# A change to a kernel

A Trainium2 kernel in Tile. Each change is traced through the code before it is run; then its result is given, and at the end why.

## The inputs

From the reference program:

~~~python
D_MODEL = 1024
BATCH = 1
SEQ = 1024
DEPTH = 1
D_MIX = D_MODEL
D_MLSTM = D_MIX // 2
N_MLSTM_HEADS = 4
MLSTM_HEAD_DIM = D_MLSTM // N_MLSTM_HEADS
D_NA = D_MIX - D_MLSTM
N_NA_HEADS = 8
NA_HEAD_DIM = D_NA // N_NA_HEADS
GRID_W = 64
WIN_H_MAX = 8
WIN_W = 16
CHUNK = 128
CONV_W = 3
N_GATE = 4 * N_MLSTM_HEADS
D_FF = 4 * D_MODEL
D_PLE = 256
RMS_EPS = 1e-6
SPLITS = (D_MLSTM, D_MLSTM, D_MLSTM, D_MLSTM, N_GATE, D_NA, D_NA, D_NA)
D_IN_PROJ = sum(SPLITS)
kernel_name = "hybrid_mlstm_natten_block"
_first_inputs = setup_inputs
_narrow_inputs = setup_inputs
~~~

The reference program's inputs, by name, type and shape:

~~~text
x: float32 [1, 1024, 1024]
p: float32 [1, 1, 1024, 256]
norm1_g: float32 [1, 1024]
w_in: float32 [1, 1024, 3600]
conv_w: float32 [1, 3, 1024]
conv_b: float32 [1, 1024]
gate_b: float32 [1, 16]
mlstm_norm_g: float32 [1, 4, 128]
q_norm_g: float32 [1, 8, 64]
k_norm_g: float32 [1, 8, 64]
rpb: float32 [1, 8, 15, 31]
w_out: float32 [1, 1024, 1024]
norm2_g: float32 [1, 1024]
w_ff1: float32 [1, 1024, 4096]
w_ff2: float32 [1, 4096, 1024]
ple_norm_g: float32 [1, 1024]
w_ple_gate: float32 [1, 1024, 1024]
w_ple_up: float32 [1, 256, 1024]
~~~

## The kernel

This version passes the check below. Parts that the changes do not touch are left out, as marked.

~~~python
import numpy as np
import concourse.bacc as _bacc
import concourse.bass as bass
import concourse.tile as tile
from concourse import mybir
from concourse._compat import with_exitstack
from concourse.bass_utils import run_bass_kernel_spmd
F32 = mybir.dt.float32
F32R = mybir.dt.float32r
AF = mybir.ActivationFunctionType
ALU = mybir.AluOpType
PSUM = bass.MemoryType.PSUM
DRAM = bass.MemoryType.DRAM
P = 128
T = 1024
D = 1024
KT = 8
NFILL = 1
NB0 = 3
LAG = 3
FINI = 2
TBJ = (0, 2, 4, 6)
MKEEP = 1
GMC = (0, 2, 3, 4, 5)
FF = 4096
NEG = -1.0e30
EPS = 1e-6
KC0 = (0, 8, 24, 40)
KW = (24, 32, 32, 24)
V_G1, V_G2, V_G3, V_CW, V_CB, V_QG, V_KG = 0, 8, 16, 24, 48, 56, 60
NVEC = 64
C_ID, C_TF, C_TB, C_MF, C_MB, C_BLK, C_CM = 0, 128, 256, 384, 512, 640, 768
NCON = 768 + sum(KW)
@with_exitstack
def tile_block(ctx, tc, xT, pT, w_in, w_out, w_ff1, w_ff2, w_gate, w_up, vecs, gate_b, ng, rpbp, con,
               outT, dbg=None):
    nc = tc.nc
    dbg = dbg or {}
    V, S, G, TE = nc.vector, nc.scalar, nc.gpsimd, nc.tensor
    def dump(name, ap):
        if name in dbg:
            nc.sync.dma_start(dbg[name], ap)
    cp = ctx.enter_context(tc.tile_pool(name="cp", bufs=1))
    big = ctx.enter_context(tc.tile_pool(name="big", bufs=1))
    wp_ctx = tc.tile_pool(name="wp", bufs=2)
    wp = wp_ctx.__enter__()
    dr = ctx.enter_context(tc.tile_pool(name="dr", bufs=1, space=DRAM))
    pmm = ctx.enter_context(tc.tile_pool(name="pmm", bufs=3, space=PSUM))
    def utile(name):
        return big.tile([P, T], F32R, tag="u", bufs=16, name=name)
    def utile32(name):
        return big.tile([P, T], F32, tag="u", bufs=16, name=name)
    def htile(name):
        return big.tile([P, T], F32, tag="h", bufs=8, name=name)
    def mmps(name):
        return pmm.tile([P, 512], F32, tag="mm", name=name)
    vec = cp.tile([P, NVEC], F32, name="vec")
    x_raw = {}
    def vcol(off, j):
        return vec[:, off + j : off + j + 1]
    cn = cp.tile([P, NCON], F32, name="cn")
    ident = cn[:, C_ID : C_ID + P]
    blk = cn[:, C_BLK : C_BLK + P]
    ones = cp.tile([P, P], F32, name="ones")
    V.memset(ones, 1.0)
    epsc = cp.tile([P, 1], F32, name="epsc")
    V.memset(epsc, EPS)
    mhalf = cp.tile([P, 64], F32, name="mhalf")
    V.memset(mhalf, -0.5)
    qgs = cp.tile([P, 4], F32, name="qgs")
    Rb = cp.tile([P, T], F32, name="Rb")
    vd = dr.tile([T, 512], F32, name="vd")
    ogd = dr.tile([T, 512], F32, name="ogd")
    nvd = dr.tile([T, 512], F32, name="nvd")
    qnd = [dr.tile([P, T], F32, name=f"qnd{t}") for t in range(8)]
    upd = [dr.tile([P, T], F32, name=f"upd{e}") for e in range(8)]
    mqd = [dr.tile([P, T], F32, name=f"mqd{t}") for t in range(8)]
    zd = [dr.tile([P, FF // 256, T], F32, name=f"zd{i}") for i in range(3)]
    zd.append(dr.tile([P, FF // 256, 512], F32, name="zd3"))
    Md = dr.tile([P, P], F32, name="Md")
    rnd = [dr.tile([16, P], F32, name=f"rnd{t}") for t in range(8)]
    tabI = [dr.tile([P, 15 * KW[cb]], F32, name=f"tabI{cb}") for cb in range(4)]
    tabU = [dr.tile([P, 15 * KW[cb]], F32, name=f"tabU{cb}") for cb in range(4)]
    last_lo = [None]
    def split(pool, raw, n, tag, name, bufs=None, act_hi=True, lo_eng=None):
        hi = pool.tile([P, n], F32R, tag=tag + "h", name=name + "h", bufs=bufs)
        lo = pool.tile([P, n], F32R, tag=tag + "l", name=name + "l", bufs=bufs)
        if act_hi:
            S.activation(hi, raw, AF.Copy)
        else:
            V.tensor_copy(hi, raw)
        last_lo[0] = (lo_eng or V).tensor_tensor(lo, raw, hi.bitcast(F32), op=ALU.subtract).ins
        return hi, lo
    def load_w(src, kt, n, name, pool=None, tag="w", act_hi=True):
        pool = pool or wp
        raw = pool.tile([P, kt * n], F32, tag=tag + "r", name=name + "r", bufs=3)
        nc.sync.dma_start(raw.rearrange("p (k n) -> p k n", n=n), src)
        hi, lo = split(pool, raw, kt * n, tag, name, act_hi=act_hi)
        v = lambda t: t.rearrange("p (k n) -> p k n", n=n)
        return v(hi), v(lo)
    def wview(w, k0, k1, c0, c1):
        return w[k0 * P : k1 * P, c0:c1].rearrange("(k p) n -> p k n", p=P)
    def passes(ahi, alo, bhi, blo):
        return ((ahi, bhi), (ahi, blo), (alo, bhi))
    def sumsq_to_rstd(acc, cols, name):
        n = len(cols)
        ps = mmps(name + "ps")
        for i in range(n):
            TE.matmul(ps[:, i : i + 1], acc[:, i * P : (i + 1) * P], ones[:, 0:1], start=True, stop=True)
        ms = cp.tile([P, KT], F32, tag="ms", name=name + "ms", bufs=2)
        V.tensor_scalar(ms[:, :n], ps[:, :n], 1.0 / D, EPS, op0=ALU.mult, op1=ALU.add)
        rs = cp.tile([P, KT], F32, tag="rs", name=name + "rs", bufs=2)
        G.tensor_tensor(rs[:, :n], ms[:, :n], mhalf[:, :n], op=ALU.pow)
        return rs
    def bcast_rstd(rs, cols, name, ps_=None):
        for i0 in range(0, len(cols), 4):
            pr = (ps_ or mmps)(f"{name}R{i0}")
            for i in range(i0, i0 + 4):
                TE.matmul(pr[:, (i - i0) * P : (i - i0 + 1) * P], rs[:, i : i + 1].broadcast_to([P, P]), ident,
                          start=True, stop=True)
            S.activation(Rb[:, cols[i0] * P : (cols[i0] + 4) * P], pr, AF.Copy)
    def sw_blocks(j, h1, h2, g1, g2, ta, tb, alloc, B, own):
        def block(nm, src, g):
            hi, lo = alloc(nm, j)
            if g is None:
                S.activation(hi, src, AF.Copy)
                V.tensor_tensor(lo, src, hi.bitcast(F32), op=ALU.subtract)
            else:
                S.activation(hi, src, AF.Copy, scale=g)
                V.scalar_tensor_tensor(lo, src, g, hi.bitcast(F32), op0=ALU.mult, op1=ALU.subtract)
            B[nm, j] = hi, lo
        b11, b12, b21, b22 = h1[:, 0:512], h1[:, 512:], h2[:, 0:512], h2[:, 512:]
        d1, t3, t2, t4 = ta[:, 0:512], ta[:, 512:], tb[:, 0:512], tb[:, 512:]
        if own:
            block("11", b11, g1)
            block("21", b21, g2)
        S.activation(t3, b12, AF.Copy, scale=g1)
        V.scalar_tensor_tensor(t3, b22, g2, t3, op0=ALU.mult, op1=ALU.subtract)
        V.scalar_tensor_tensor(t2, b11, g1, t3, op0=ALU.mult, op1=ALU.add)
        if own:
            block("22", b22, g2)
        block("t2", t2, None)
        G.tensor_tensor(d1, b12, b11, op=ALU.subtract)
        block("t3", t3, None)
        block("t1", d1, g1)
        V.scalar_tensor_tensor(t4, b21, g2, t2, op0=ALU.mult, op1=ALU.subtract)
        block("t4", t4, None)
    def sw_prep(nm, srcs, s1, E_):
        raw = []
        for f in range(2):
            r = wp.tile([P, T], F32, tag="wr", name=f"{nm}_{f}r", bufs=3)
            nc.sync.dma_start(r.rearrange("p (k n) -> p k n", n=P), srcs[f])
            raw.append(r)
        a11, a12, a21, a22 = raw[0][:, 0:512], raw[0][:, 512:], raw[1][:, 0:512], raw[1][:, 512:]
        w = {}
        def put(t_, n, names, x_):
            hi, lo = split(wp, t_, n, "w", f"{nm}_{x_}")
            v = lambda y_: y_.rearrange("p (s k n) -> p s k n", k=4, n=P)
            for i, y_ in enumerate(names):
                w[y_] = v(hi)[:, i], v(lo)[:, i]
        put(raw[0], T, ("11", "12"), "a")
        E_.tensor_tensor(s1, a21, a22, op=ALU.add)
        E_.tensor_tensor(a21, a11, a21, op=ALU.subtract)
        E_.tensor_tensor(a11, s1, a11, op=ALU.subtract)
        E_.tensor_tensor(a12, a12, a11, op=ALU.subtract)
        put(raw[0], T, ("s2", "s4"), "b")
        put(raw[1], T, ("s3", "22"), "c")
        w["ins"] = last_lo[0]
        put(s1, 512, ("s1",), "d")
        return w
    def sw_prods(nm, w, B, z, part, ps_):
        def prod(an, bn):
            ps = ps_(f"{nm}_{an}_{bn}")
            for j in range(4):
                for i, (x_, y_) in enumerate(passes(w[an][0][:, j], w[an][1][:, j], *B[bn, j])):
                    TE.matmul(ps, x_, y_, start=j == 0 and i == 0, stop=j == 3 and i == 2)
            return ps
        add = lambda o, a, b: V.tensor_tensor(o, a, b, op=ALU.add)
        c11, c12, c21, u2 = z[0][:, 0:512], z[0][:, 512:], z[1][:, 0:512], z[1][:, 512:]
        if part == 0:
            S.activation(u2, prod("11", "11"), AF.Copy)
            add(c11, u2, prod("12", "21"))
            add(u2, u2, prod("s2", "t2"))
        else:
            add(c12, u2, prod("s4", "22"))
            add(u2, u2, prod("s3", "t3"))
            add(c21, u2, prod("22", "t4"))
            p5 = prod("s1", "t1")
            add(c12, c12, p5)
            add(u2, u2, p5)
    nps = [0]
    def ps_mix(pool, tag):
        def ps_(name):
            nps[0] += 1
            return mmps(name) if nps[0] % 8 in (5, 6, 7) else pool.tile([P, 512], F32, tag=tag, name=name)
        return ps_
    uhi, ulo = [], []
    gates = cp.tile([P, KT, 16], F32, name="gates")
    gk = {n: cp.tile([P, 64], F32, name=n) for n in ("aa", "MP", "wpv", "wj", "enm")}
    pj_ctx = tc.tile_pool(name="pj", bufs=2)
    pj = pj_ctx.__enter__()
    ngb = pj.tile([P, 512], F32, name="ngb", bufs=1)
    gbb = pj.tile([P, 16], F32, name="gbb", bufs=1)
    m0p_ctx = tc.tile_pool(name="m0p", bufs=5, space=PSUM)
    m0p = m0p_ctx.__enter__()
    def tok_proj(c0, nm, evac, steps=None):
        ws = [load_w(wview(w_in, k, k + 4, c0, c0 + 256), 4, 256, f"{nm}_{k}") for k in (0, 4)]
        return (steps or tok_steps)(ws, nm, evac)
    def tok_steps(ws, nm, evac):
        for j in range(KT):
            js = slice(j * P, (j + 1) * P)
            ps = mmps(f"{nm}p{j}")
            for k in range(KT):
                wh, wl = ws[k // 4]
                for i, (a, b) in enumerate(passes(uhi[k][:, js], ulo[k][:, js], wh[:, k % 4], wl[:, k % 4])):
                    TE.matmul(ps[:, :256], a, b, start=k == 0 and i == 0, stop=k == KT - 1 and i == 2)
            t_ = pj.tile([P, 256], F32, tag="B", name=f"{nm}t{j}", bufs=3)
            evac(t_, ps[:, :256], j)
            yield
    def tok_halves(ws, nm, evac):
        pss = [(mmps(f"{nm}p{j}") if j > 4 else m0p.tile([P, 512], F32, tag="m0", name=f"{nm}p{j}"))[:, :256] for j in range(KT)]
        for k in range(KT):
            wh, wl = ws[k // 4]
            for j in range(KT):
                js = slice(j * P, (j + 1) * P)
                ps = pss[j]
                for i, (a, b) in enumerate(passes(uhi[k][:, js], ulo[k][:, js], wh[:, k % 4], wl[:, k % 4])):
                    TE.matmul(ps, a, b, start=k == 0 and i == 0, stop=k == KT - 1 and i == 2)
                if k == KT - 1:
                    evac(pj.tile([P, 256], F32, tag="B", name=f"{nm}t{j}", bufs=3), ps, j)
            yield
    def proj_o(q, steps=None):
        cs = slice(q * 256, (q + 1) * 256)
        def evac(t_, ps, j):
            S.activation(t_, ps, AF.Sigmoid, scale=rs1[:, j : j + 1])
            V.tensor_tensor(t_, t_, ngb[:, cs], op=ALU.mult)
            nc.sync.dma_start(ogd[j * P : (j + 1) * P, cs], t_)
        return tok_proj(1536 + q * 256, f"o{q}", evac, steps)
    def proj_nv(q):
        def evac(t_, ps, j):
            S.activation(t_, ps, AF.Copy, scale=rs1[:, j : j + 1])
            nc.sync.dma_start(nvd[j * P : (j + 1) * P, q * 256 : (q + 1) * 256], t_)
        return tok_proj(3088 + q * 256, f"nv{q}", evac)
    with tc.tile_pool(name="m0", bufs=2) as m0:
        acc = wp.tile([P, T], F32, tag="wl", name="acc")
        def tm_weights(g, interleave=None):
            n = 256 + 16 * (g == 0)
            hi = m0.tile([P, KT, n], F32R, tag="tmh", name=f"tm{g}h")
            lo = m0.tile([P, KT, n], F32R, tag="tml", name=f"tm{g}l")
            def put(ks, cs, raw):
                S.activation(hi[:, ks, cs], raw, AF.Copy)
                V.tensor_tensor(lo[:, ks, cs], raw, hi[:, ks, cs].bitcast(F32), op=ALU.subtract)
            for k in range(0, KT, 2):
                raw = wp.tile([P, 2, 256], F32, tag="wr", name=f"tm{g}r{k}", bufs=3)
# ... lines 255 to 259 left out
                if k == 0 and g == 0:
                    raw = wp.tile([P, KT, 16], F32, tag="wr", name="tmgr", bufs=3)
# ... lines 262 to 264 left out
        def load_x(k):
            xr = wp.tile([P, T], F32, tag="wh", name=f"xr{k}")
# ... lines 267 to 272 left out
            else:
                sq = wp.tile([P, T], F32, tag="wl", name=f"sq{k}")
                S.activation(sq, xr, AF.Square)
                (V if k % 3 == 0 else G).tensor_tensor(acc, acc, sq, op=ALU.add)
            uhi.append(h)
            ulo.append(l)
        pu = {}
        uph = m0.tile([P, 2, T], F32R, tag="tmh", name="uph")
        upl = m0.tile([P, 2, T], F32R, tag="tml", name="upl")
        for k in range(2):
            prw, urw = (wp.tile([P, T], F32, tag="wr", name=f"{nm}raw{k}", bufs=3) for nm in "pu")
            ph = m0.tile([P, T], F32R, tag="uph", name=f"p{k}h")
            pl = m0.tile([P, T], F32R, tag="upl", name=f"p{k}l")
# ... lines 286 to 295 left out
        for e in range(8):
            up = htile(f"up{e}")
            es = slice(e * P, (e + 1) * P)
            for hf in range(2):
                hs = slice(hf * 512, (hf + 1) * 512)
                ps = m0p.tile([P, 512], F32, tag="m0", name=f"up{e}_{hf}")
                for k in range(2):
                    (wh, wl), (ph, pl) = pu["u", k], pu["p", k]
                    for i, (a, b) in enumerate(passes(wh[:, es], wl[:, es], ph[:, hs], pl[:, hs])):
                        TE.matmul(ps, a, b, start=k == 0 and i == 0, stop=k == 1 and i == 2)
                S.activation(up[:, hs], ps, AF.Copy)
            ups.append(up)
        g0w = tm_weights(0, interleave=load_x)
        for e in range(8):
            nc.gpsimd.dma_start(upd[e], ups[e])
        nc.sync.dma_start(cn, con)
        nc.sync.dma_start(ngb, ng.broadcast_to([P, 512]))
        nc.sync.dma_start(gbb, gate_b.broadcast_to([P, 16]))
        tus = [htile(f"tus{i}") for i in range(2)]
        for t_ in tus:
# ... lines 316 to 318 left out
        def tm_mm(ps, n, k, w, j, first, last):
            js = slice(j * P, (j + 1) * P)
            for i, (a, b) in enumerate(passes(uhi[k][:, js], ulo[k][:, js], w[0][:, k], w[1][:, k])):
                TE.matmul(ps[:, :n], a, b, start=first and i == 0, stop=last and i == 2)
        def tm_evac(g, j, ps):
            r = rs1[:, j : j + 1]
            S.activation(vt[j][:, g * 256 : g * 256 + 256], ps[:, 0:256], AF.Copy, scale=r)
            if g == 0:
                V.scalar_tensor_tensor(gates[:, j, :], ps[:, 256:272], r, gbb, op0=ALU.mult, op1=ALU.add)
            else:
                nc.scalar.dma_start(vd[j * P : (j + 1) * P, :], vt[j])
        def tables(cb):
# ... lines 331 to 334 left out
            for h in range(8):
                src = bass.AP(rpbp.tensor, rpbp.offset + h * 15 * 47 + c_off, [[1, 16], [47, 15], [1, kw]])
                nc.scalar.dma_start(tu[h * 16 : (h + 1) * 16], src)
            V.tensor_tensor(tu, tu, cn[:, None, co : co + kw].broadcast_to([P, 15, kw]), op=ALU.add)
            nc.gpsimd.dma_start(tabU[cb], tu.rearrange("p a b -> p (a b)"))
            V.memset(tu[:, 0:3], NEG)
            V.memset(tu[:, 11:15], NEG)
            nc.gpsimd.dma_start(tabI[cb], tu.rearrange("p a b -> p (a b)"))
        pss = [m0p.tile([P, 512], F32, tag="m0", name=f"tmp0_{j}") for j in range(5)]
        pss += [mmps(f"tmp0_{j}") for j in (5, 6)]
        for k in range(KT):
            for j in range(7):
                tm_mm(pss[j], 272, k, g0w, j, k == 0, k == KT - 1)
        rs1 = sumsq_to_rstd(acc, range(KT), "n1")
        pss.append(mmps("tmp0_7"))
        for k in range(KT):
            tm_mm(pss[7], 272, k, g0w, 7, k == 0, k == KT - 1)
        g1w = tm_weights(1)
        for j in range(8):
            tm_evac(0, j, pss[j])
        bcast_rstd(rs1, range(KT), "n1", lambda n_: m0p.tile([P, 512], F32, tag="m0", name=n_))
        o0 = proj_o(0, tok_halves)
        for j in range(KT):
            ps = m0p.tile([P, 512], F32, tag="m0", name=f"tmp1_{j}")
            for k in range(KT):
                tm_mm(ps, 256, k, g1w, j, k == 0, k == KT - 1)
            tm_evac(1, j, ps)
            if j in TBJ:
                tables(TBJ.index(j))
        dump("rs1", rs1)
        dump("gates", gates)
    def run(it, n=None):
        for i, _ in enumerate(it):
            if n is not None and i == n - 1:
                return
    qk_m, na, B1 = {}, {}, {}
    with tc.tile_pool(name="pq", bufs=1) as pq:
        psq = ps_mix(m0p, "m0")
        def t_alloc(nm, j):
            t_ = pq.tile([P, 2, 512], F32R, tag="b", bufs=16, name=f"u{nm}_{j}")
            return t_[:, 0], t_[:, 1]
        def t_blocks(j):
            xs = []
            for s in range(2):
                k = j + 4 * s
                xs.append(htile(f"x{k}"))
                nc.sync.dma_start(xs[s], xT[k * P : (k + 1) * P, :])
                for h_ in range(2):
                    hs = slice(h_ * 512, (h_ + 1) * 512)
                    B1[f"{s + 1}{h_ + 1}", j] = uhi[k][:, hs], ulo[k][:, hs]
            sw_blocks(j, xs[0], xs[1], vcol(V_G1, j), vcol(V_G1, j + 4), htile(f"ta{j}"), htile(f"tb{j}"), t_alloc, B1, False)
        def qk_prep(c):
            pr, na_ = c // 2, c % 2
            cols = [(2064 if na_ else 0) + 512 * i + pr * P for i in range(2)]
            s1 = pq.tile([P, 512], F32, tag="s1", name=f"s1q_{c}")
            return sw_prep(f"wq{c}", [wview(w_in, 0, 8, c0, c0 + P) for c0 in cols], s1, V if c == 0 else G)
        def finish_m(h, z):
            for isk in range(2):
                t, r = 2 * h + isk, z[isk]
                G.tensor_tensor(r, r, Rb, op=ALU.mult)
                ct = isk * 4 + h
                y = htile(f"mqk{t}")
                S.activation(y, r, AF.Identity, scale=vcol(V_CW, ct * 3 + 1), bias=vcol(V_CB, ct))
                V.scalar_tensor_tensor(y[:, 1:T], r[:, 0 : T - 1], vcol(V_CW, ct * 3), y[:, 1:T], op0=ALU.mult, op1=ALU.add)
                V.scalar_tensor_tensor(y[:, 0 : T - 1], r[:, 1:T], vcol(V_CW, ct * 3 + 2), y[:, 0 : T - 1], op0=ALU.mult, op1=ALU.add)
                S.activation(r, y, AF.Sigmoid)
                if isk:
                    S.activation(y, y, AF.Copy, scale=P ** -0.5)
                G.tensor_tensor(y, y, r, op=ALU.mult)
                if h >= MKEEP:
                    nc.scalar.dma_start(mqd[t], y)
                else:
                    qk_m[t] = y
        def finish_n(pr, z):
            for isk in range(2):
                t, r = 2 * pr + isk, z[isk]
                G.tensor_tensor(r, r, Rb, op=ALU.mult)
                nc.scalar.dma_start(qnd[t], r)
                sq = htile(f"nsq{t}")
                S.activation(sq, r, AF.Square)
                na[t] = sq
        def na_ssq(t):
            sq = na[t]
            pss = mmps(f"ns{t}")
            for c in range(8):
                TE.matmul(pss[:, c:16:8], sq[:, c * P : (c + 1) * P], blk[:, 0:P:64], start=True, stop=True)
            ms = cp.tile([P, 16], F32, tag="nms", name=f"nms{t}", bufs=2)
            V.tensor_scalar(ms, pss[:, 0:16], 1.0 / 64, EPS, op0=ALU.mult, op1=ALU.add)
            G.tensor_tensor(ms, ms, mhalf[:, 0:16], op=ALU.pow)
            na[t] = ms
        def na_store(t):
            pst = mmps(f"nt{t}")
            TE.transpose(pst[:16, 0:P], na[t], ident)
            rT = pj.tile([16, P], F32, tag="nrT", name=f"nrT{t}", bufs=1)
            V.tensor_copy(rT, pst[:16, 0:P])
            nc.sync.dma_start(rnd[t], rT)
        def gate_math():
            sc_ = htile("gsc")
            g5 = gates.rearrange("p c (d t h) -> p d t h c", d=2, t=2)
            lf = sc_[0:P, 0:64].rearrange("p (d h c) -> p d h c", d=2, h=4)
            ab = sc_[0:P, 64:128].rearrange("p (d h c) -> p d h c", d=2, h=4)
            wv_ = sc_[0:P, 128:192].rearrange("p (d h c) -> p d h c", d=2, h=4)
            rc_ = sc_[0:P, 192:256].rearrange("p (d h c) -> p d h c", d=2, h=4)
            for d_ in range(2):
                V.tensor_copy(lf[:, d_], g5[:, d_, 1])
            V.scalar_tensor_tensor(ab, lf, -1.0, lf, op0=ALU.mult, op1=ALU.max)
            S.activation(ab, ab, AF.Exp, scale=-1.0)
            V.tensor_scalar(wv_, ab, 1.0, None, op0=ALU.add)
            V.reciprocal(rc_.rearrange("p d h c -> p (d h c)"), wv_.rearrange("p d h c -> p (d h c)"))
            e2 = sc_[0:P, 256:320].rearrange("p (d h c) -> p d h c", d=2, h=4)
            V.scalar_tensor_tensor(e2, wv_, -1.0, ab, op0=ALU.add, op1=ALU.subtract)
            V.tensor_tensor(e2, e2, rc_, op=ALU.mult)
            S.activation(wv_, wv_, AF.Ln)
            V.tensor_tensor(wv_, wv_, e2, op=ALU.subtract)
            V.scalar_tensor_tensor(lf, lf, 0.0, wv_, op0=ALU.min, op1=ALU.subtract)
            fl = lambda t_: t_.rearrange("p d h c -> p (d h c)")
            lff = fl(lf)
            yield
            gps = mmps("gps")
            TE.matmul(gps[:, 0:32], cn[:, C_TF : C_TF + P], lff[:, 0:32], start=True, stop=True)
            TE.matmul(gps[:, 32:64], cn[:, C_TB : C_TB + P], lff[:, 32:64], start=True, stop=True)
            TE.matmul(gps[:, 64:128], ones, lff, start=True, stop=True)
# ... lines 457 to 482 left out
            MP = gk["MP"]
            V.memset(MP, 0.0)
            for d_ in range(2):
                for h in range(4):
                    o = d_ * 32 + h * 8
                    if d_ == 0:
                        dst, s0, s1 = MP[:, o + 1 : o + 8], maxa[:, o : o + 7], bl[:, o : o + 7]
                    else:
                        dst = MP[:, o : o + 7][:, ::-1]
                        s0 = maxa[:, o + 1 : o + 8][:, ::-1]
                        s1 = bl[:, o + 1 : o + 8][:, ::-1]
                    V.tensor_tensor_scan(dst, s0, s1, 0.0, ALU.max, ALU.add)
            Mx = sc_[0:P, 832:896]
            V.tensor_tensor(Mx, MP, maxa, op=ALU.max)
            MW = sc_[0:P, 896:1024]
            Mt = MW[:, 0:64]
            V.tensor_tensor(Mt, gps3[:, 64:128], MP, op=ALU.max)
            wpv = gk["wpv"]
            V.tensor_tensor(wpv, MP, Mx, op=ALU.subtract)
            S.activation(wpv, wpv, AF.Exp)
            wj = gk["wj"]
            V.tensor_tensor(wj, aa, Mx, op=ALU.subtract)
            S.activation(wj, wj, AF.Exp)
            enm = gk["enm"]
            V.tensor_tensor(enm, bcum, Mt, op=ALU.add)
            S.activation(enm, enm, AF.Exp, scale=-1.0)
            V.tensor_tensor(MW[:, 64:128], MP, Mt, op=ALU.subtract)
            S.activation(MW[:, 64:128], MW[:, 64:128], AF.Exp)
            yield
            gps4 = mmps("gps4")
            TE.transpose(gps4[:, 0:P], MW, ident)
            MT_ = pj.tile([P, P], F32, name="MT_", bufs=1)
            V.tensor_copy(MT_, gps4[:, 0:P])
            nc.sync.dma_start(Md, MT_)
            dump("aa", aa)
            dump("Mt", Mt)
            dump("MP", MP)
            dump("bcum", bcum)
        run(o0, 4)
        w = qk_prep(0)
        run(o0)
        for j in range(4):
            t_blocks(j)
        gm = gate_math()
        zs = {}
        def finish_qk(c):
            if c % 2:
                finish_n(c // 2, zs.pop(c))
            else:
                finish_m(c // 2, zs.pop(c))
        for c in range(8):
            z = zs[c] = htile(f"zq{c}"), htile(f"zk{c}")
            sw_prods(f"q{c}", w, B1, z, 0, psq)
            if c:
                with tc.issue_after(w["ins"]):
                    finish_qk(c - 1)
            if c in GMC:
                next(gm, None)
            if c > 2 and c % 2:
                na_ssq(c - 3)
            sw_prods(f"q{c}", w, B1, z, 1, psq)
            if c > 2 and c % 2:
                na_ssq(c - 2)
            if c > 3 and c % 2 == 0:
                na_store(c - 4)
                na_store(c - 3)
            if c + 1 < 8:
                w = qk_prep(c + 1)
        finish_qk(7)
    m0p_ctx.__exit__(None, None, None)
    y_m = []
    aa, MP, wpv, wj, enm = (gk[n] for n in ("aa", "MP", "wpv", "wj", "enm"))
    m1p_ctx = tc.tile_pool(name="m1p", bufs=1, space=PSUM)
    m1p = m1p_ctx.__enter__()
    with tc.tile_pool(name="m1", bufs=2) as m1:
        heads = {}
        def mlstm_front(h):
            for t in (2 * h, 2 * h + 1):
                if t not in qk_m:
                    qk_m[t] = htile(f"mq{t}")
                    nc.sync.dma_start(qk_m[t], mqd[t])
            q, k = qk_m[2 * h], qk_m[2 * h + 1]
            y = htile(f"y{h}")
            G.memset(y[:, 0:1], 0.0)
            cs = lambda c: slice(c * P, (c + 1) * P)
            vh = m1.tile([P, 8, 130], F32, tag="vh", name=f"vh{h}")
            nc.sync.dma_start(vh[:, :, 0:P], vd[:, cs(h)].rearrange("(c p) e -> p c e", p=P))
            G.memset(vh[:, :, P:130], 1.0)
            Es, qw = [], []
            for d_ in range(2):
                o = d_ * 32 + h * 8
                row = lambda r_: Md[r_ : r_ + 8, :].rearrange("c l -> (c l)")[None, :].broadcast_to([P, T])
                mb = m1.tile([P, 8, P], F32, tag="mb", name=f"mb{h}_{d_}", bufs=3)
                mbf = mb.rearrange("p c l -> p (c l)")
                nc.sync.dma_start(mbf, row(o))
                w = m1.tile([P, 8, P], F32, tag="qw", name=f"qw{h}_{d_}", bufs=3)
                wf = w.rearrange("p c l -> p (c l)")
                nc.sync.dma_start(wf, row(64 + o))
                msk = cn[:, C_MB : C_MB + P] if d_ else cn[:, C_MF : C_MF + P]
                G.tensor_tensor(mb, mb, msk[:, None, :].broadcast_to([P, 8, P]), op=ALU.add)
                for c in range(8):
                    S.activation(mb[:, c], mb[:, c], AF.Exp, scale=-1.0, bias=aa[:, o + c : o + c + 1])
                V.tensor_tensor(wf, wf, q, op=ALU.mult)
                Es.append(mb)
                qw.append(w)
            heads[h] = y, vh, Es, qw, q, k
        def mlstm_front2(h):
            y, vh, Es, qw, q, k = heads[h]
            cs = lambda c: slice(c * P, (c + 1) * P)
            kt = m1.tile([P, 8, P], F32, tag="kt", name=f"kt{h}", bufs=1)
            for g in range(2):
                pt = m1p.tile([P, 4, P], F32, tag="t", name=f"pt{h}_{g}")
                for c in range(4):
                    TE.transpose(pt[:, c], k[:, cs(4 * g + c)], ident)
                S.activation(kt[:, 4 * g : 4 * g + 4], pt, AF.Copy)
                pS = m1p.tile([P, 4, P], F32, tag="s", name=f"pS{h}_{g}")
                for c in range(4):
                    TE.matmul(pS[:, c], k[:, cs(4 * g + c)], q[:, cs(4 * g + c)], start=True, stop=True)
                for d_ in range(2):
                    e = Es[d_][:, 4 * g : 4 * g + 4]
                    V.tensor_tensor(e, pS, e, op=ALU.mult)
            heads[h] = y, vh, Es, qw, kt
        def mlstm_sweeps(h):
            y, vh, Es, qw, kt = heads.pop(h)
            hh = m1.tile([P, 8, P], F32, tag="hh", name=f"hh{h}", bufs=2)
            ms = m1.tile([P, 8], F32, tag="hms", name=f"hms{h}")
            st = [None, None]
            seen = set()
            for i in range(8):
                if i == FINI and h:
                    with tc.issue_after(pe_last.ins), tc.issue_after(dve_last.ins):
                        mlstm_finish(h - 1)
                for d_ in range(2):
                    o = d_ * 32 + h * 8
                    c = 7 - i if d_ else i
                    C = st[d_]
                    col = slice(o + c, o + c + 1)
                    num = m1p.tile([P, 129], F32, tag="num", name=f"num{h}_{d_}_{c}", bufs=2)
                    if i:
                        TE.matmul(num, qw[d_][:, c], C, start=True, stop=False)
                    pe_last = TE.matmul(num, Es[d_][:, c], vh[:, c, 0:129], start=i == 0, stop=True)
                    if i < 7:
                        wv = m1.tile([P, 129], F32, tag="wv", name=f"wv{h}_{d_}_{c}", bufs=3)
                        G.tensor_scalar(wv, vh[:, c, 0:129], wj[:, col], 1.0, op0=ALU.mult, op1=ALU.mult)
                        kv = m1p.tile([P, 129], F32, tag="kv", name=f"kv{h}_{d_}_{c}", bufs=1)
                        TE.matmul(kv, kt[:, c], wv, start=True, stop=True)
                        Cn = m1.tile([P, 129], F32, tag="C", name=f"C{h}_{d_}_{c}", bufs=4)
                        if i:
                            V.scalar_tensor_tensor(Cn, C, wpv[:, col], kv, op0=ALU.mult, op1=ALU.add)
                        else:
                            V.tensor_copy(Cn, kv)
                        st[d_] = Cn
                    den = m1.tile([P, 2], F32, tag="den", name=f"den{h}_{d_}_{c}", bufs=4)
                    V.tensor_tensor(den[:, 0:1], num[:, P : P + 1], enm[:, col], op=ALU.max)
                    V.scalar_tensor_tensor(den[:, 0:1], num[:, P : P + 1], -1.0, den[:, 0:1], op0=ALU.mult, op1=ALU.max)
                    dve_last = V.reciprocal(den[:, 1:2], den[:, 0:1])
                    if c not in seen:
                        seen.add(c)
                        S.activation(hh[:, c], num[:, 0:P], AF.Copy, scale=den[:, 1:2])
                    else:
                        V.scalar_tensor_tensor(hh[:, c], num[:, 0:P], den[:, 1:2], hh[:, c], op0=ALU.mult, op1=ALU.add)
                        sq = m1.tile([P, P], F32, tag="hsq", name=f"hsq{h}_{c}", bufs=2)
                        S.activation(sq, hh[:, c], AF.Square, accum_out=ms[:, c : c + 1])
            V.tensor_scalar(ms, ms, 1.0 / P, EPS, op0=ALU.mult, op1=ALU.add)
            rs = m1.tile([P, 8], F32, tag="hrs", name=f"hrs{h}")
            G.tensor_tensor(rs, ms, mhalf[:, 0:8], op=ALU.pow)
            heads[-1 - h] = y, rs, hh
        def mlstm_finish(h):
            y, rs, hh = heads.pop(-1 - h)
            ogs = m1.tile([P, 8, P], F32, tag="ogs", name=f"ogs{h}", bufs=1)
            nc.sync.dma_start(ogs, ogd[:, h * P : (h + 1) * P].rearrange("(c p) e -> p c e", p=P))
            for g in range(2):
                pt = m1p.tile([P, 4, P], F32, tag="t", name=f"py{h}_{g}")
                for c in range(4 * g, 4 * g + 4):
                    V.scalar_tensor_tensor(hh[:, c], hh[:, c], rs[:, c : c + 1], ogs[:, c], op0=ALU.mult, op1=ALU.mult)
                    TE.transpose(pt[:, c - 4 * g], hh[:, c], ident)
                S.activation(y[:, g * 512 : (g + 1) * 512], pt.rearrange("p c l -> p (c l)"), AF.Copy)
            y_m.append(y)
            dump(f"y{h}", y)
        mlstm_front(0)
        nv0 = proj_nv(0)
        run(nv0)
        na_store(4)
        na_store(5)
        na_ssq(6)
        mlstm_front2(0)
        o1 = proj_o(1)
        for h in range(4):
            mlstm_sweeps(h)
            if h < 3:
                run(o1, 3)
                mlstm_front(h + 1)
                mlstm_front2(h + 1)
            if h == 0:
                na_ssq(7)
            if h == 1:
                na_store(6)
                na_store(7)
        mlstm_finish(3)
    m1p_ctx.__exit__(None, None, None)
    if dbg.get("stop") == "m1":
        return
    yhi, ylo = [], []
    with tc.tile_pool(name="m2", bufs=2) as m2, tc.tile_pool(name="m2p", bufs=2, space=PSUM) as m2p:
        for h in range(4):
            a, b = utile(f"yh{h}"), utile(f"yl{h}")
            S.activation(a, y_m[h], AF.Copy)
            V.tensor_tensor(b, y_m[h], a.bitcast(F32), op=ALU.subtract)
            yhi.append(a)
            ylo.append(b)
        nv3 = nvd.rearrange("(r c) e -> r c e", c=64)
        def load_vw(pr):
            vw = m2.tile([P, 4, 4, P], F32, tag="vw", name=f"vw{pr}")
            for cb in range(4):
                kw = KW[cb]
                for rc in range(4):
                    nc.sync.dma_start(vw[0 : 4 * kw, rc, cb, :],
                                      nv3[rc * 4 : rc * 4 + 4, KC0[cb] : KC0[cb] + kw, pr * P : (pr + 1) * P])
            return vw
        def unit_order(t_, rb):
            v = t_.rearrange("p (b r c i) -> p b c r i", b=2, r=8, c=4)[:, rb]
            return v[:, :, ::-1, ::-1]
        nv1 = proj_nv(1)
        hres = []
        pv_last = [None]
        TQ = (nc.sync, nc.gpsimd)
        def natten_pair(pr):
            vw = load_vw(pr)
            qr = m2.tile([P, T], F32, tag="nraw", name=f"qr{pr}")
            kr = m2.tile([P, T], F32, tag="nraw", name=f"kr{pr}")
            for t, raw in ((2 * pr, qr), (2 * pr + 1, kr)):
                nc.sync.dma_start(raw, qnd[t])
                rb_ = m2.tile([P, T], F32, tag="nrn", name=f"nrb{t}", bufs=1)
                nc.sync.dma_start(rb_, rnd[t].rearrange("(h c) l -> h (c l)", h=2)[:, None, :].broadcast_to([2, 64, T]))
                gcol = vcol(V_KG, pr) if t % 2 else qgs[:, pr : pr + 1]
                V.scalar_tensor_tensor(raw, raw, gcol, rb_, op0=ALU.mult, op1=ALU.mult)
            kh = m2.tile([P, T], F32R, tag="kh", name=f"kh{pr}", bufs=1)
            kl = m2.tile([P, T], F32R, tag="kl", name=f"kl{pr}", bufs=1)
            qh = m2.tile([P, 8, P], F32R, tag="qh", name=f"qh{pr}", bufs=1)
            ql = m2.tile([P, 8, P], F32R, tag="ql", name=f"ql{pr}", bufs=1)
            S.activation(kh, kr, AF.Copy)
            V.tensor_tensor(kl, kr, kh.bitcast(F32), op=ALU.subtract)
            uo = lambda t_, rb: t_[:, rb * 4 : rb * 4 + 4].rearrange("p c (r i) -> p c r i", i=16)
            for rb in range(2):
                V.tensor_copy(uo(qh, rb), unit_order(qr, rb))
                V.tensor_tensor(uo(ql, rb), unit_order(qr, rb), uo(qh, rb).bitcast(F32), op=ALU.subtract)
            ya, yb = utile(f"yh{4 + pr}"), utile(f"yl{4 + pr}")
            g3 = lambda t_: t_.rearrange("p (r c) -> p r c", c=64)
            for rb in range(2):
                pv = m2p.tile([P, 4, P], F32, tag="pv", name=f"pv{pr}_{rb}", bufs=1)
                for cb in range(4):
# ... lines 734 to 736 left out
                    tab = m2.tile([P, 2, 384], F32, tag="tab", name=f"tab{pr}_{u}", bufs=3)
                    io, bo = (0, 64) if rb == 0 else (64, 0)
                    r_0, a0, dead = (4, 0, 8) if rb == 0 else (0, 4, 0)
                    for tb, p0, r0, c0, nr in ((tabI[cb], io, 0, 0, 12), (tabU[cb], bo, r_0, a0, 8)):
                        for s in range(2):
                            src = bass.AP(tb.tensor, tb.offset + (2 * pr + s) * 16 * 15 * kw + r0 * kw,
                                          [[kw, 4], [15 * kw, 16], [1, nr * kw]])
                            TQ[s].dma_start(tab[p0 : p0 + 64, s, c0 * kw : (c0 + nr) * kw], src)
                    G.memset(tab[bo : bo + 64, :, dead * kw : (dead + 4) * kw], NEG)
                    pts = []
                    for s in range(2):
                        hp = slice(64 * s, 64 * s + 64)
                        sc = m2p.tile([P, 12, kw], F32, tag="sc", name=f"sc{pr}_{u}_{s}")
# ... lines 750 to 753 left out
                        st = m2.tile([P, 4], F32, tag="st", name=f"st{pr}_{u}_{s}", bufs=4)
# ... lines 755 to 759 left out
                        pt = m2p.tile([P, 3, P], F32, tag="pt", name=f"pt{pr}_{u}_{s}")
                        for j in range(3):
                            TE.transpose(pt[: 4 * kw, j], pb[:, j * 4 * kw : (j + 1) * 4 * kw], ident)
                        pT = m2.tile([P, 3, P], F32, tag="pT", name=f"pT{pr}_{u}_{s}", bufs=2)
                        if s:
                            V.tensor_copy(pT[: 4 * kw], pt[: 4 * kw])
                        else:
                            S.activation(pT[: 4 * kw], pt[: 4 * kw], AF.Copy)
                        pts.append(pT)
                    for j in range(3):
                        for s in range(2):
# ... lines 771 to 775 left out
                V.tensor_tensor(unit_order(yb, rb), pv4, unit_order(ya, rb).bitcast(F32), op=ALU.subtract)
            yhi.append(ya)
            ylo.append(yb)
            dump(f"yb{pr}", ya.bitcast(F32))
        def out_proj(k0, k1):
            nk = k1 - k0
            for e0 in range(0, 8, 2):
                wh, wl = load_w(wview(w_out, k0, k1, e0 * P, (e0 + 2) * P), nk, 2 * P, f"wo{k0}_{e0}")
                for e in (e0, e0 + 1):
                    hres.append(htile(f"h{e}"))
                    nc.sync.dma_start(hres[e], xT[e * P : (e + 1) * P, :])
                    ec = slice((e - e0) * P, (e - e0 + 1) * P)
                    for half in range(2):
                        out_part(e, half, k0, wh[:, :, ec], wl[:, :, ec], mmps)
        def out_part(e, half, k0, wh, wl, ps_):
            nk = wh.shape[1]
            hs = slice(half * 512, (half + 1) * 512)
            ps = ps_(f"op{k0}_{e}_{half}")
            for k in range(nk):
                for i, (a, b) in enumerate(passes(wh[:, k], wl[:, k], yhi[k0 + k][:, hs], ylo[k0 + k][:, hs])):
                    TE.matmul(ps, a, b, start=k == 0 and i == 0, stop=k == nk - 1 and i == 2)
            V.tensor_tensor(hres[e][:, hs], hres[e][:, hs], ps, op=ALU.add)
        def out_w(j, k0, k1):
            nk = k1 - k0
            raw = wp.tile([P, 2, nk, P], F32, tag="wr", name=f"wo{k0}_{j}r", bufs=3)
            for s in range(2):
                e = j + 4 * s
                nc.sync.dma_start(raw[:, s], wview(w_out, k0, k1, e * P, (e + 1) * P))
            wh, wl = split(wp, raw.rearrange("p s k n -> p (s k n)"), 2 * nk * P, "w", f"wo{k0}_{j}")
            v = lambda t_: t_.rearrange("p (s k n) -> p s k n", s=2, n=P)
            return v(wh), v(wl)
        def out_pair(j, k0, w, ps_):
            for s in range(2):
                for half in range(2):
                    out_part(j + 4 * s, half, k0, w[0][:, s], w[1][:, s], ps_)
        natten_pair(0)
        run(nv1)
        natten_pair(1)
        natten_pair(2)
# ... lines 815 to 819 left out
    NC_ = FF // 256
    NB = 17
    ffp_ctx = tc.tile_pool(name="ffp", bufs=5, space=PSUM)
    ffp = ffp_ctx.__enter__()
    ps_ = ps_mix(ffp, "ff")
    with tc.tile_pool(name="ff1", bufs=1) as ff1:
        B = {}
        acc2 = utile32("acc2")
        def sq_acc(acc, src, name):
            sq = utile32(name)
            S.activation(sq, src, AF.Square)
            G.tensor_tensor(acc, acc, sq, op=ALU.add)
        def b_alloc(nm, j):
            if len(B) < NB:
                t_ = ff1.tile([P, 2, 512], F32R, tag="b", bufs=NB, name=f"b{nm}_{j}")
            else:
                t_ = utile(f"b{nm}_{j}").rearrange("p (a b) -> p a b", a=2)
            return t_[:, 0], t_[:, 1]
        def blocks(j):
            h1, h2 = hres[j], hres[j + 4]
            sw_blocks(j, h1, h2, vcol(V_G2, j), vcol(V_G2, j + 4), utile32(f"ta{j}_"), utile32(f"tb{j}_"), b_alloc, B, True)
            for i, t_ in enumerate((h1, h2)):
                if j == 0 and i == 0:
                    S.activation(acc2, t_, AF.Square)
                else:
                    sq_acc(acc2, t_, f"sq2_{j}_{i}")
        def prep(c):
            s1 = ff1.tile([P, 512], F32, tag="s1", name=f"s1_{c}")
            return sw_prep(f"w1_{c}", [wview(w_ff1, 0, 8, (2 * c + f) * P, (2 * c + f + 1) * P) for f in range(2)],
                           s1, V if c == 0 else G)
        def ff2_early(c):
            return zsplit(utile32(f"zr2_{c}"), utile(f"zh2_{c}"), utile(f"zl2_{c}"), zd[2][:, c]), w2_blocks(2, c)
        zt = {}
        sk, dv = {}, []
        def w2raw(i, c, rows, e0, e1, pool, tag, bufs):
            raw = pool.tile([P, T], F32, tag=tag, name=f"w2r{i}_{c}", bufs=bufs)
            n = e1 - e0
            for s, f in enumerate(rows):
                nc.sync.dma_start(raw[:, s * n : (s + 1) * n], w_ff2[f * P : (f + 1) * P, e0:e1])
            return raw
        def w2_blocks(i, c):
            wr = wp, "wr", 3
            if i == 0:
# ... lines 863 to 871 left out
                hl = wp.tile([P, T], F32R, tag="wh", name=f"w2h0_{c}"), wp.tile([P, T], F32R, tag="wl", name=f"w2l0_{c}")
# ... lines 873 to 877 left out
            if i == 1:
                src = sk.pop(c)
            elif i == 2:
                src = w2raw(i, c, (2 * c + 1, 2 * c), 0, 512, *wr)
# ... lines 882 to 884 left out
        def zsplit(raw, hi, lo, src):
            nc.sync.dma_start(raw, src)
            S.activation(hi, raw, AF.Copy)
            dv.append(V.tensor_tensor(lo, raw, hi.bitcast(F32), op=ALU.subtract).ins)
            return hi, lo
        def products(c, w, part):
            if part == 0:
                zt[c] = utile32(f"z{c}_0"), utile32(f"z{c}_1")
            sw_prods(f"p{c}", w, B, zt[c], part, ps_)
        def finish(c):
            z = zt.pop(c)
            for z_ in z:
                V.scalar_tensor_tensor(z_, z_, 0.0, Rb, op0=ALU.max, op1=ALU.mult)
                S.activation(z_, z_, AF.Square)
            b11, b12, b21, b22 = z[0][:, 0:512], z[0][:, 512:], z[1][:, 0:512], z[1][:, 512:]
            tz = utile32(f"tz{c}")
            t3, t2 = tz[:, 0:512], tz[:, 512:]
            def put(i, s, src):
                nc.scalar.dma_start(zd[i][:, c, s * 512 : (s + 1) * 512], src)
# ... lines 904 to 924 left out
        for c in range(NC_):
# ... lines 926 to 928 left out
            if c == 1:
                bcast_rstd(rs2, range(KT), "n2")
                finish(0)
            products(c, w, 1)
            if c == 0:
                rs2 = sumsq_to_rstd(acc2, range(KT), "n2")
            if c + 1 < NC_:
                w = prep(c + 1)
# ... lines 937 to 940 left out
    with tc.tile_pool(name="ff2", bufs=2) as ff2:
        acc3, hg3 = {}, {}
        ADD = {"P1": ((0, 0), (0, 1), (1, 0), (1, 1)), "P2": ((0, 0),), "P3": ((0, 1),), "P4": ((1, 0),),
               "P5": ((0, 1), (1, 1)), "P6": ((0, 1), (1, 0), (1, 1)), "P7": ((1, 0), (1, 1))}
        def zload(i, c):
            t_ = [ff2.tile([P, T], dt, tag=x_, name=f"{x_}{i}_{c}") for x_, dt in (("zr", F32), ("zh", F32R), ("zl", F32R))]
            return zsplit(*t_, zd[i][:, 2 * c : 2 * c + 2].rearrange("p c t -> p (c t)") if i == 3 else zd[i][:, c])
        def step(i, c):
            with tc.issue_after(dv[-LAG]):
                return zload(i, c), w2_blocks(i, c)
        ev = []
        def ff2_sweep(i, nxt, names, ops, between, nadd):
            ps = {(n, e): ps_(f"f2_{n}_{e}") for n in names for e in range(4)}
            nst = NC_ // 2 if i == 3 else NC_
            for c in range(nst):
                (zh, zl), (wh, wl) = ops[c] if c < len(ops) else step(i, c)
                for s in range(2):
                    ss = slice(s * 512, (s + 1) * 512)
                    n = names[s % len(names)]
                    st, sp = c == 0 and (s == 0 or len(names) == 2), c == nst - 1 and (s == 1 or len(names) == 2)
                    for e in range(4):
                        es = slice(s * 512 + e * P, s * 512 + (e + 1) * P)
                        for k, (a, b) in enumerate(passes(wh[:, es], wl[:, es], zh[:, ss], zl[:, ss])):
                            pe_last = TE.matmul(ps[n, e], a, b, start=st and k == 0, stop=sp and k == 2)
                for _ in range(min(nadd, len(ev))):
                    add_h(*ev.pop(0))
                for f_, *a_ in between.get(c, ()):
                    f_(*a_)
            ops = [step(nxt, 0)] if nxt is not None else None
            for k, n in enumerate(names):
                for e in range(4):
                    src = ps[n, e]
                    if len(ADD[n]) > 1:
                        src = ff2.tile([P, 512], F32, tag=("gp", "up", "sq", "acc")[e], name=f"ev{n}_{e}")
# ... lines 975 to 980 left out
        def add_h(t, r, e, src):
            o = hres[4 * r + e][:, t * 512 : (t + 1) * 512]
            V.tensor_tensor(o, o, src, op=ALU.add)
        def norm_half(hf, e0=0, e1=8):
            hs = slice(hf * 512, (hf + 1) * 512)
            if e0 == 0:
                acc3[hf] = ff2.tile([P, 512], F32, tag="acc", name=f"acc3_{hf}")
            for e in range(e0, e1):
# ... lines 989 to 995 left out
                else:
                    sq = ff2.tile([P, 512], F32, tag="sq", name=f"sq3_{hf}_{e}")
# ... lines 998 to 1000 left out
        def gate_w(e):
            src, nm = wview(w_gate, 0, 8, e * P, (e + 1) * P), f"wg{e}"
            raw = wp.tile([P, T], F32, tag="wr", name=nm + "r", bufs=3)
            nc.sync.dma_start(raw.rearrange("p (k n) -> p k n", n=P), src)
            hl = split(wp, raw, T, "w", nm) if e < 2 else split(ff2, raw, T, "z", nm) if e < 4 else split(ff2, raw, T, "g", nm, bufs=4)
            gw[e] = [t_.rearrange("p (k n) -> p k n", n=P) for t_ in hl]
        def gate_mm(e, hf):
            ps = ps_(f"g{hf}_{e}")
            for k in range(KT):
                b = hg3[hf, k]
                for i, (x_, y_) in enumerate(passes(gw[e][0][:, k], gw[e][1][:, k], b[:, 0], b[:, 1])):
                    TE.matmul(ps, x_, y_, start=k == 0 and i == 0, stop=k == KT - 1 and i == 2)
            return ps
        def gate_evac(e, hf, ps):
            hs = slice(hf * 512, (hf + 1) * 512)
            up = ff2.tile([P, 512], F32, tag="up", name=f"up{hf}_{e}")
            nc.sync.dma_start(up, upd[e][:, hs])
            t_ = ff2.tile([P, 512], F32, tag="gp", name=f"gp{hf}_{e}")
            V.tensor_tensor(t_, ps, Rb[:, hs], op=ALU.mult)
            S.activation(t_, t_, AF.Sigmoid)
            V.tensor_tensor(t_, t_, up, op=ALU.mult)
            V.tensor_tensor(hres[e][:, hs], hres[e][:, hs], t_, op=ALU.add)
            nc.sync.dma_start(outT[e * P : (e + 1) * P, hs], hres[e][:, hs])
        GE = (4, 5, 6, 7, 2, 3, 0, 1)
# ... lines 1025 to 1070 left out
def _pack(x, p, norm1_g, w_in, conv_w, conv_b, gate_b, mlstm_norm_g, q_norm_g, k_norm_g, rpb,
# ... lines 1072 to 1078 left out
    C = np.ascontiguousarray
# ... lines 1080 to 1086 left out
def kernel(**inputs):
    arrays = _pack(**inputs)
    nc = _bacc.Bacc("TRN2", target_bir_lowering=False, num_devices=1)
    aps = [
        nc.dram_tensor(n, v.shape, mybir.dt.from_np(v.dtype), kind="ExternalInput").ap()
        for n, v in arrays.items()
    ]
    outT = nc.dram_tensor("outT", (D, T), F32, kind="ExternalOutput").ap()
    with tile.TileContext(nc) as tc:
        tile_block(tc, *aps, outT)
    r = run_bass_kernel_spmd(nc, [arrays], core_ids=[0])
    return np.ascontiguousarray(r.results[0]["outT"].T)[None]
~~~

## The check

Each version is built for the chip and then run in the instruction-level simulator with its race detector on. The run must end, and the outputs must be finite and agree with the reference within bounds. A version can fail by a data race, a semaphore race, a deadlock, NaN or inf, wrong values, a read of memory that it has not written, or a refusal by the build. The simulator fills memory that was never written with NaN and refuses most reads of bytes that still belong to an earlier tile. Tile gives a tile its slot at its first write; tiles of one tag take their slots in the order in which the code first writes them, while other ready work may be reordered; a deadlock over slots is found when the kernel is built.

## Change 1, to the kernel above

~~~diff
--- before.py
+++ after.py
@@ -20,7 +20,8 @@
 LAG = 3
 FINI = 2
 TBJ = (0, 2, 4, 6)
-MKEEP = 1
+MKEEP = 0
+ORD = ('m0', 'n0', 'm1', 'n1', 'm2', 'm3', 'n2', 'n3')
 GMC = (0, 2, 3, 4, 5)
 FF = 4096
 NEG = -1.0e30
@@ -384,14 +385,14 @@
                     B1[f"{s + 1}{h_ + 1}", j] = uhi[k][:, hs], ulo[k][:, hs]
             sw_blocks(j, xs[0], xs[1], vcol(V_G1, j), vcol(V_G1, j + 4), htile(f"ta{j}"), htile(f"tb{j}"), t_alloc, B1, False)
         def qk_prep(c):
-            pr, na_ = c // 2, c % 2
+            pr, na_ = int(ORD[c][1]), ORD[c][0] == "n"
             cols = [(2064 if na_ else 0) + 512 * i + pr * P for i in range(2)]
             s1 = pq.tile([P, 512], F32, tag="s1", name=f"s1q_{c}")
             return sw_prep(f"wq{c}", [wview(w_in, 0, 8, c0, c0 + P) for c0 in cols], s1, V if c == 0 else G)
-        def finish_m(h, z):
+        def finish_m(h, z, E_):
             for isk in range(2):
                 t, r = 2 * h + isk, z[isk]
-                G.tensor_tensor(r, r, Rb, op=ALU.mult)
+                E_.tensor_tensor(r, r, Rb, op=ALU.mult)
                 ct = isk * 4 + h
                 y = htile(f"mqk{t}")
                 S.activation(y, r, AF.Identity, scale=vcol(V_CW, ct * 3 + 1), bias=vcol(V_CB, ct))
@@ -405,10 +406,10 @@
                     nc.scalar.dma_start(mqd[t], y)
                 else:
                     qk_m[t] = y
-        def finish_n(pr, z):
+        def finish_n(pr, z, E_):
             for isk in range(2):
                 t, r = 2 * pr + isk, z[isk]
-                G.tensor_tensor(r, r, Rb, op=ALU.mult)
+                E_.tensor_tensor(r, r, Rb, op=ALU.mult)
                 nc.scalar.dma_start(qnd[t], r)
                 sq = htile(f"nsq{t}")
                 S.activation(sq, r, AF.Square)
@@ -526,10 +527,8 @@
         gm = gate_math()
         zs = {}
         def finish_qk(c):
-            if c % 2:
-                finish_n(c // 2, zs.pop(c))
-            else:
-                finish_m(c // 2, zs.pop(c))
+            (finish_m if ORD[c][0] == "m" else finish_n)(int(ORD[c][1]), zs.pop(c), G if c < 7 else V)
+        todo = []
         for c in range(8):
             z = zs[c] = htile(f"zq{c}"), htile(f"zk{c}")
             sw_prods(f"q{c}", w, B1, z, 0, psq)
@@ -538,14 +537,17 @@
                     finish_qk(c - 1)
             if c in GMC:
                 next(gm, None)
-            if c > 2 and c % 2:
-                na_ssq(c - 3)
+            if c > 1 and ORD[c - 2][0] == "n":
+                t = 2 * int(ORD[c - 2][1])
+                na_ssq(t)
+                todo.append(t)
             sw_prods(f"q{c}", w, B1, z, 1, psq)
-            if c > 2 and c % 2:
-                na_ssq(c - 2)
-            if c > 3 and c % 2 == 0:
-                na_store(c - 4)
-                na_store(c - 3)
+            if c > 1 and ORD[c - 2][0] == "n":
+                na_ssq(t + 1)
+                todo.append(t + 1)
+            elif todo:
+                na_store(todo.pop(0))
+                na_store(todo.pop(0))
             if c + 1 < 8:
                 w = qk_prep(c + 1)
         finish_qk(7)
@@ -579,7 +581,7 @@
                 wf = w.rearrange("p c l -> p (c l)")
                 nc.sync.dma_start(wf, row(64 + o))
                 msk = cn[:, C_MB : C_MB + P] if d_ else cn[:, C_MF : C_MF + P]
-                G.tensor_tensor(mb, mb, msk[:, None, :].broadcast_to([P, 8, P]), op=ALU.add)
+                (G if h else V).tensor_tensor(mb, mb, msk[:, None, :].broadcast_to([P, 8, P]), op=ALU.add)
                 for c in range(8):
                     S.activation(mb[:, c], mb[:, c], AF.Exp, scale=-1.0, bias=aa[:, o + c : o + c + 1])
                 V.tensor_tensor(wf, wf, q, op=ALU.mult)
@@ -661,23 +663,24 @@
             dump(f"y{h}", y)
         mlstm_front(0)
         nv0 = proj_nv(0)
+        run(nv0, 4)
+        na_ssq(4)
         run(nv0)
-        na_store(4)
-        na_store(5)
-        na_ssq(6)
         mlstm_front2(0)
+        na_ssq(5)
         o1 = proj_o(1)
         for h in range(4):
             mlstm_sweeps(h)
+            if h == 0:
+                na_ssq(6)
+                na_ssq(7)
             if h < 3:
                 run(o1, 3)
                 mlstm_front(h + 1)
                 mlstm_front2(h + 1)
-            if h == 0:
-                na_ssq(7)
             if h == 1:
-                na_store(6)
-                na_store(7)
+                for t in todo + [4, 5, 6, 7]:
+                    na_store(t)
         mlstm_finish(3)
     m1p_ctx.__exit__(None, None, None)
     if dbg.get("stop") == "m1":
~~~

### Trace

1. The hunks in order.
- Constants: `MKEEP` goes from 1 to 0, and `ORD` is new.
- `qk_prep`: head/pair and kind come from `ORD[c]`; this touches `w_in` columns.
- `finish_m`, `finish_n`: the Rb multiply takes engine `E_`.
- `finish_qk`: dispatches by `ORD`, with G for c<7 and V for c=7.
- Loop: `na_ssq`/`na_store` are driven by `ORD[c - 2]` and the list `todo` (tags "nms", "h", "mm", "nrT").
- `mlstm_front`: the mask add is on V for h=0.
- m1 phase: ssq 4 to 7 move here, and stores 4 to 7 all come at h==1.

2. Does `ORD` cover every item once? It gives m0, n0, m1, n1, m2, m3, n2, n3, so each of m0..m3 and n0..n3 appears once. For c=6 the columns are 2064+256 and 2576+256, which are q and k of pair 2. `finish_qk(c - 1)` reads the same `ORD` entry as the prep of that c, so weights and finish agree.

3. The loop by hand.
- c=0, 1: the test `c > 1` is false and `todo` is empty.
- c=2: ORD[0] is m0; nothing.
- c=3: ORD[1] is n0, so t=0, ssq 0, then ssq 1, `todo`=[0,1]. `finish_qk(1)` ran at c=2, so `na[0]` and `na[1]` hold squares.
- c=4: ORD[2] is m1, stores 0 and 1.
- c=5: ORD[3] is n1, ssq 2 and 3.
- c=6: ORD[4] is m2, stores 2 and 3.
- c=7: ORD[5] is m3 and `todo` is empty; nothing.
`t` is always set in the same trip before `na_ssq(t + 1)`. Pair 2 finishes at c=7 and pair 3 after the loop.

4. Are rows 4 to 7 each normalised and stored once? `run(nv0, 4)` returns after four yields, then `na_ssq(4)`; `run(nv0)` resumes the same generator for j=4..7. Then come ssq 5 after `mlstm_front2(0)`, ssq 6 and 7 after sweep 0, and at h==1 the list `[] + [4, 5, 6, 7]`. All eight `rnd[t]` are written before `natten_pair` reads them.

5. `MKEEP = 0`: who writes `mqd[0]` and `mqd[1]`? In `finish_m(0)` the test `h >= MKEEP` is now true, so `nc.scalar.dma_start(mqd[t], y)` writes both. `mlstm_front(0)` finds `t not in qk_m` and loads them. `mqd` has eight tiles. The write on the ACT queue and the read on the SP queue share a DRAM tile; the Trainium skill's DMA page says queue placement orders nothing and the completion semaphore must be awaited. Both ends name the tracked tile `mqd[t]`, so the dependency is recorded and the wait is generated.

6. Slots of tag "h", bufs 8. At c=5: z4 (2), z5 (2), nsq2, nsq3, gsc if still open, mqk4: eight. mqk5 is the ninth; z4's first half is free after the sigmoid product of mqk4, and mqk4 after its store. Neither needs mqk5. After the loop: nsq4 to nsq7 (4), z7 (2), mq0, mq1 make eight; y0 takes a z7 slot once its Square and `qnd` store finish, or nsq4's after the ns4 matmuls. None of these needs y0. Before `mlstm_front(1)` every nsq has its matmul reader traced. The two slots that mqk0 and mqk1 once held throughout are gone, so pressure falls.

7. Slots of tag "nms", bufs=2. `ms` of ssq t is held until `TE.transpose(pst[:16, 0:P], na[t], ident)` in `na_store(t)`. The old code never had more than two open. Now ms4 and ms5 are both held when `na_ssq(6)` wants a third, and `na_store(4)` is written only at h==1. Is this a cycle? `V.tensor_scalar(ms, pss...)` for 6 waits on the release of ms4, hence on transpose nt4, a later instruction in the code.

8. Does nt4 need ms6 or ms7? Its input is ms4, finished. Its output is an "mm" tile, of which there are three. ns6 and ns7 hold two, since their only readers are the blocked tensor_scalars. Tiles between ns7 and nt4 in "mm" order are o1 p0, p1, p2, then p3, p4, p5, each evacuated by ACT before the next needs the third slot; `front2` and the sweeps use m1p. So nt4 gets the third slot, `V.tensor_copy(rT...)` frees it, and ms4 is released. ms6 is then written and ns6's bank freed; nt5 does the same for ms7. nt6 follows ms6's pow. "nrT" with one slot waits only for its DMA.

9. Could another edge close the loop? `issue_after(pe_last.ins)` and `issue_after(dve_last.ins)` at sweep 1 tie `mlstm_finish(0)` to sweep instructions, none tied to ms6. nsq6 and nsq7 are freed by matmuls ns6 and ns7, which need only banks. The sweeps, `front(1)` and `front(2)` read no rstd of the na rows. The graph is acyclic provided the scheduler passes over the blocked tensor_scalar, which reordering of ready work permits. Had it kept V in code order, sweep 1's vector work would sit behind ms6 and stall. This is a real residual risk.

10. Engine changes. `finish_n(3)` on V multiplies SBUF by SBUF, and the h=0 mask add on V has two SBUF inputs starting at partition 0; both are legal, with no PSUM operand. `finish_qk(7)` runs outside `issue_after`, so its V instructions get no extra edge. For c<7 the multiply stays on G. Dependencies through mb into the Exp are per tile.

11. PSUM: the moved `na_ssq` calls use pmm, open throughout, with m1p's 1+1+2+1 banks beside its three: eight. Each ssq matmul is `start=True, stop=True` on columns `c:16:8`, never accumulated afterwards, so a cleared bit does no harm. Part of `gate_math` is left out; its five `next` trips are unchanged.

12. Weighing: values, orders and DRAM producers all match. The riskiest new access is ms6's first write with both "nms" slots held; it is closed by the third "mm" slot letting `na_store(4)`'s transpose go first. The forecast is a pass, with a deadlock over slots at build as the main alternative.

Verdict before the run: it passes the check (chance of passing: 72 in 100).

### Result

The version passed the check.

## Why change 1 passed

A near version produced NaN or inf:

~~~text
NonfiniteError: rnd4_115 has 131072 nan elements, 100%
~~~

From that version to this one:

~~~diff
--- before.py
+++ after.py
@@ -664,21 +664,22 @@
         mlstm_front(0)
         nv0 = proj_nv(0)
+        run(nv0, 4)
+        na_ssq(4)
         run(nv0)
         mlstm_front2(0)
+        na_ssq(5)
         o1 = proj_o(1)
         for h in range(4):
             mlstm_sweeps(h)
+            if h == 0:
+                na_ssq(6)
+                na_ssq(7)
             if h < 3:
                 run(o1, 3)
                 mlstm_front(h + 1)
                 mlstm_front2(h + 1)
-            if h == 0:
-                for t in todo:
+            if h == 1:
+                for t in todo + [4, 5, 6, 7]:
                     na_store(t)
-                na_ssq(6)
-                na_ssq(7)
-            if h == 1:
-                na_store(6)
-                na_store(7)
         mlstm_finish(3)
     m1p_ctx.__exit__(None, None, None)
~~~

The easiest place to break was the tail of the norm rows. `na_ssq` and `na_store` in the loop handle `ORD[c - 2]`, so the last trip, c=7, sees `m3`. Entries 6 and 7, `n2` and `n3`, are never reached, and `todo` is empty after the loop. Rows 4 to 7 depend wholly on the calls in the m1 phase: `na_ssq(4)`, `na_ssq(5)`, `na_ssq(6)`, `na_ssq(7)` and `todo + [4, 5, 6, 7]`.

The near version lacked the first two and stored `todo` (empty) plus rows 6 and 7. Nothing wrote `rnd[4]` or `rnd[5]`. `natten_pair(2)` then reads `rnd[4]` through a broadcast to `[2, 64, T]`: 2 × 64 × 1024 = 131072 elements, the count in the message, all NaN. The rule comes from the check's text: unwritten memory is NaN.

The second risk is the tag "nms" with `bufs=2`. The statistics of rows 4 and 5 hold both slots until `na_store(4)` and `na_store(5)`, written after `na_ssq(6)` and `na_ssq(7)`. The banks of rows 6 and 7 take two of three "mm" slots. The third serves the `o1` tiles and then the transpose of row 4, which frees a slot. The build found no cycle.

On a chip. No chip run of this version is shown, and a pass in the simulator leaves that open.

The trace in hindsight. The forecast was right. Step 4 decided it: it counted rows 4 to 7 through `todo + [4, 5, 6, 7]` and placed all four sums of squares. Step 3 supplied the empty `todo`, and the near version's message confirms that without those calls row 4 is unwritten. Steps 7 and 8 found the slot squeeze and followed it in the right order. One line of step 1 is inexact: of the sums of squares 4 to 7, only 4 and 5 move into the m1 phase from the loop; `na_ssq(6)` and `na_ssq(7)` were already there and only change place. Nothing later rests on it. Step 9 left open whether the scheduler would pass over the blocked `V.tensor_scalar`; that rested on the stated reordering, and the finished build settles it. Step 11 leaned on partly unseen `gate_math` only for the unchanged trips.

To carry over. When a loop handles items a fixed number of trips late and their order is changed, list which items remain after the last trip and find, for each, the later line that computes and stores it. Then count how many of their results are held at once against the tag's `bufs`.
